# A change to a kernel

A Trainium2 kernel in raw Bass. Each change is traced through the code before it is run; then its result is given, and at the end why.

## The inputs

From the reference program:

~~~python
D_MODEL = 1024
BATCH = 1
SEQ = 256
DEPTH = 2
CHUNK = 64
Q_BLOCK = 128
EPS = 1e-6
MASK_VALUE = -1e30
TINY = 1e-30
H_A = 4
DK_A = D_MODEL // 16
DV_A = 2 * DK_A
ROT_DIM = DK_A // 4
ROPE_THETA = 500000.0
H_B = 4
DK_B = D_MODEL // 16
DV_B = D_MODEL // 16
C_WIDTH = D_MODEL // 4
CONV_WIDTH = 3
D_MIX = H_A * DV_A + H_B * DV_B + C_WIDTH
SPLIT_SIZES = (H_A * 2 * DK_A, H_A * 2 * DK_A, H_A * DV_A,
               H_B * DK_B, H_B * DK_B, H_B * DV_B, H_B * DV_B,
               C_WIDTH, C_WIDTH, C_WIDTH)
D_IN = H_A * (4 * DK_A + DV_A) + H_B * (2 * DK_B + 2 * DV_B) + 3 * C_WIDTH
N_GROUPS = 4
EXPERTS_PER_GROUP = 8
N_EXPERTS = N_GROUPS * EXPERTS_PER_GROUP
TOP_K_INNER = 2
D_EXPERT = D_MODEL // 2
MOE_BLOCK = 256
kernel_name = "hymba_style_hybrid_diffattn_hgrn2_shortconv_hmoe"
_drawn_inputs = setup_inputs
def setup_inputs(seed: int = 0) -> dict:
    key = jax.random.key(seed)
    ks = jax.random.split(key, 24)
    f32 = jnp.float32
    def nrm(k, shape, scale):
        return jax.random.normal(k, shape, f32) * scale
    def gain(k, shape):
        return 1.0 + 0.02 * jax.random.normal(k, shape, f32)
    x = jax.random.normal(ks[0], (BATCH, SEQ, D_MODEL), f32)
    offsets = jax.random.randint(ks[1], (BATCH, 1), 0, 64, dtype=jnp.int32) * CHUNK
    positions = (offsets + jnp.arange(SEQ, dtype=jnp.int32)[None, :]).astype(jnp.int32)
    return {
        "x": x,
        "positions": positions,
        "norm_mix_g": gain(ks[2], (DEPTH, D_MODEL)),
        "w_in": nrm(ks[3], (DEPTH, D_MODEL, D_IN), D_MODEL ** -0.5),
        "attn_q_norm_g": gain(ks[4], (DEPTH, DK_A)),
        "attn_k_norm_g": gain(ks[5], (DEPTH, DK_A)),
        "lambda_q1": nrm(ks[6], (DEPTH, DK_A), 0.1),
        "lambda_k1": nrm(ks[7], (DEPTH, DK_A), 0.1),
        "lambda_q2": nrm(ks[8], (DEPTH, DK_A), 0.1),
        "lambda_k2": nrm(ks[9], (DEPTH, DK_A), 0.1),
        "attn_subln_g": gain(ks[10], (DEPTH, DV_A)),
        "hgrn_lower_bounds": nrm(ks[11], (DEPTH, H_B * DK_B), 0.5),
        "hgrn_norm_g": gain(ks[12], (DEPTH, DV_B)),
        "conv_w": nrm(ks[13], (DEPTH, CONV_WIDTH, C_WIDTH), CONV_WIDTH ** -0.5),
        "w_out": nrm(ks[14], (DEPTH, D_MIX, D_MODEL), D_MIX ** -0.5),
        "norm_ffn_g": gain(ks[15], (DEPTH, D_MODEL)),
        "router_group_w": nrm(ks[16], (DEPTH, D_MODEL, N_GROUPS), D_MODEL ** -0.5),
        "router_group_b": nrm(ks[17], (DEPTH, N_GROUPS), 0.01),
        "router_expert_w": nrm(ks[18], (DEPTH, D_MODEL, N_EXPERTS), D_MODEL ** -0.5),
        "router_expert_b": nrm(ks[19], (DEPTH, N_EXPERTS), 0.01),
        "expert_w_gate": nrm(ks[20], (DEPTH, N_EXPERTS, D_MODEL, D_EXPERT), D_MODEL ** -0.5),
        "expert_w_up": nrm(ks[21], (DEPTH, N_EXPERTS, D_MODEL, D_EXPERT), D_MODEL ** -0.5),
        "expert_w_down": nrm(ks[22], (DEPTH, N_EXPERTS, D_EXPERT, D_MODEL), D_EXPERT ** -0.5),
    }
def setup_inputs(seed=0):
    import zlib
    import numpy as np
    out = dict(_drawn_inputs(seed))
    spreads = {}
    factors = {'attn_k_norm_g': 2.931,
     'hgrn_lower_bounds': 2.819,
     'hgrn_norm_g': 4.457,
     'router_group_b': 14.993,
     'router_expert_b': 10.726,
     'lambda_q2': 3.245,
     'attn_subln_g': 3.07,
     'norm_ffn_g': 3.719}
    for name, (base, spread) in spreads.items():
        noise = np.random.default_rng([zlib.crc32(name.encode()), seed]).standard_normal(out[name].shape)
        drawn = base * np.exp(spread * noise) if base else spread * noise
        out[name] = __import__('jax').numpy.asarray(drawn.astype(out[name].dtype))
    for name, factor in factors.items():
        out[name] = (out[name] * factor).astype(out[name].dtype)
    return out
~~~

## The kernel

This version passes the check below. Parts that the changes do not touch are left out, as marked.

~~~python
import math
from contextlib import ExitStack
import numpy as np
import concourse.bass as bass
from concourse import mybir
F32 = mybir.dt.float32
I32 = mybir.dt.int32
U32 = mybir.dt.uint32
ALU = mybir.AluOpType
ACT = mybir.ActivationFunctionType
AX = mybir.AxisListType.X
ds = bass.ds
P = 128
# ... lines 14 to 23 left out
    def __init__(self, sem, per, credit=0):
        self.sem, self.per, self.credit = sem, per, credit
    def after(self, turn, n):
        return turn * self.per + (n + self.credit)
class Chain:
    def __init__(self, signal, turn):
        self.own, self.turn, self.sem, self.n = signal, turn, signal.sem, 0
# ... lines 31 to 37 left out
def hybrid_trunk(nc, a, out):
    DEPTH, D = a["norm_mix_g"].shape
    SEQ = a["x"].shape[1]
    D_IN = a["w_in"].shape[2]
    TI = SEQ // P
    KT = D // P
# ... lines 44 to 59 left out
    CAP = 32
    UG = 4
    GROUPS = NE // UG
    MAXX = SEQ * NK // CAP
# ... lines 64 to 66 left out
    SLOT = 4096
# ... lines 68 to 71 left out
    with ctx:
        def sb(name, shape, dt=F32):
            return ctx.enter_context(nc.sbuf_tensor(name, shape, dt))
        def sig(name, per, credit=0):
            return Signal(ctx.enter_context(nc.semaphore(name)), per, credit)
# ... lines 77 to 79 left out
        hT = sb("hT", [P, KT, SEQ])
        mixT = hT
        ident = sb("ident", [P, P])
        before = sb("before", [P, P])
# ... lines 84 to 128 left out
        ye = u[:, 4:6, :].rearrange("p a n -> p (a n)")
        ye_last = u[:, 10, 0:2 * P]
# ... lines 131 to 133 left out
        gatT = u[:, 7, TI * P:2 * TI * P]
        gtmp_first = u[:, 8, 0:TI * P].rearrange("p (i c) -> p i c", i=TI)
        spread, spreadT = gtmp, u[:, 7, 0:TI * P]
# ... lines 137 to 190 left out
        psum = ctx.enter_context(nc.psum_tensor("psum", [P, 8, 512], F32))
        bank = [psum[:, i, :] for i in range(8)]
# ... lines 193 to 209 left out
        FIRST = [(3, IN_ROWS, 5), (2, AHEAD, IN_MAPS), (0, 1, IN_WORK), (4, XTRA, ASIDE)]
        SECOND = [(2, 3, 5), SET_C, SET_B, SET_A]
        SECOND_ODD = [(3, 2, 5)] + SECOND[1:]
        LATER = [SET_B, SET_A, SET_B, SET_A]
        LAST = [SET_C, SET_B, SET_A, SET_C]
# ... lines 215 to 220 left out
        def slot(s):
            if s == IN_MAPS:
                return maps[:, :, :].rearrange("p m n -> p (m n)")
            if s == IN_WORK:
                return work[:, 0:8, :].rearrange("p m n -> p (m n)")
            return ring[:, s, :]
        def down_tiles(s):
            if s == ASIDE:
                early = hT[:, :, :].rearrange("p (j k) t -> p j (k t)", j=2)
                return [early[:, j, :] for j in range(2)] + [x[:, j, :] for j in range(2)]
            tiles = slot(s).rearrange("p (j n) -> p j n", j=4)
# ... lines 232 to 238 left out
        pos_in, rows_in, out_done = sig("pos_in", 0), sig("rows_in", 0), sig("out_done", 0)
# ... lines 240 to 243 left out
        gain_in, params_in, router_in = sig("gain_in", 0), sig("params_in", 0), sig("router_in", 0)
        ring_full = [sig(f"ring_full{s}", 16 * loads(s, NE - 1))
# ... lines 246 to 256 stand in the diff
        sums_ok, h_ok, ht_ps, ht_sb = sig("sums_ok", 4), sig("h_ok", 2), sig("ht_ps", 8), sig("ht_sb", 8)
        rstd_ok, row_ps, row_sb = sig("rstd_ok", 1), sig("row_ps", 1), sig("row_sb", 1)
# ... lines 259 to 278 left out
        class Experts:
            def __init__(self, t, full):
                self.dve = sig(t + "dve", DVE_G, 1)
                self.gat_ok = sig(t + "gat_ok", 1)
                self.sel_ok, self.gath_ps, self.xg_ok = sig(t + "sel_ok", 1), sig(t + "gath_ps", 2), sig(t + "xg_ok", 2)
# ... lines 284 to 290 stand in the diff
        extra = Experts("x_", xring_full)
        block = ctx.enter_context(nc.Block())
        IN_TURN = [(part, i) for i in range(UG) for part in ("up", "down")]
# ... lines 294 to 301 stand in the diff
            e.wait_ge(routed.sem, routed.after(l, 1))
            settle(e)
            count = e.value_load(xinfo[0:1, l:l + 1, 0:1], min_val=0, max_val=MAXX // UG)
            prior = e.value_load(xinfo[0:1, l:l + 1, 1:2], min_val=0, max_val=DEPTH * MAXX // UG)
            return count, prior
# ... lines 307 to 310 left out
        def stream_ready(e, l, i):
            if l == 0:
                e.wait_ge(x_in[i].sem, 16)
            else:
                e.wait_ge(taken_dve.sem, taken_dve.after(l - 1, i + 1))
                e.wait_ge(taken_act.sem, taken_act.after(l - 1, i + 1))
        def rows(name):
# ... lines 318 to 322 left out
        def _(e):
# ... lines 324 to 329 left out
            def first_section(l):
# ... lines 331 to 334 left out
                for n in range(4):
                    part = slice(2 * n, 2 * n + 2)
# ... lines 337 to 349 left out
            for n, name in enumerate(("lambda_q1", "lambda_k1", "lambda_q2", "lambda_k2")):
                e.dma_start(lamv[:, n, :, :], rows(name)).then_inc(params_in.sem, 16)
            for n, name in enumerate(("attn_q_norm_g", "attn_k_norm_g")):
                e.dma_start(qkg[:, n, :, :], rows(name)).then_inc(params_in.sem, 16)
            e.dma_start(subg[:, :, :], rows("attn_subln_g")).then_inc(params_in.sem, 16)
            e.dma_start(hng[:, :, :], rows("hgrn_norm_g")).then_inc(params_in.sem, 16)
# ... lines 356 to 362 left out
            for l in range(DEPTH):
                w_out = a["w_out"][l:l + 1].rearrange("l (k p) n -> p (l k) n", k=KT)
                def part(full, s, ex, n):
                    if n < 2:
                        src = a[("expert_w_gate", "expert_w_up")[n]][l:l + 1, ds(ex, 1)].rearrange("l e (p k) n -> p (l e k n)", k=KT)
                        e.dma_start(slot(s), src).then_inc(full[s].sem, 16)
                    else:
                        src = a["expert_w_down"][l:l + 1, ds(ex, 1)].rearrange("l e (p j) n -> p (l e j) n", p=P)
                        e.dma_start(slot(s).rearrange("p (j n) -> p j n", j=4), src).then_inc(full[s].sem, 16)
                def half_down(dst, s, ex, half):
                    src = a["expert_w_down"][l:l + 1, ds(ex, 1)].rearrange("l e (p j) n -> p (l e j) n", p=P)
                    e.dma_start(dst, src[:, 2 * half:2 * half + 2, :]).then_inc(ring_full[s].sem, 16)
                def unit(full, S, turn, i, ex, at=LATER, back=2):
                    sg, su, sd = placed(l, at[i])
# ... lines 377 to 379 left out
                    e.wait_ge(S.ye_ps.sem, S.ye_ps.after(turn, i + 1 - back))
                    part(full, sd, ex, 2)
                first = l * GROUPS
                if l:
# ... lines 384 to 386 left out
                    e.wait_ge(main.ye_ps.sem, main.ye_ps.after(first, -2))
# ... lines 388 to 391 left out
                if l:
                    e.wait_ge(main.ye_ps.sem, main.ye_ps.after(first, -1))
# ... lines 394 to 404 left out
                for n, name in enumerate(("cb", "bi1")):
# ... lines 406 to 428 left out
                part(ring_full, place(l, FIRST[2][0]), 2, 0)
                part(ring_full, place(l, FIRST[2][1]), 2, 1)
# ... lines 431 to 437 stand in the diff
                e.wait_ge(gate_read.sem, gate_read.after(l, 1))
                part(ring_full, gate_slot, 4, four.index(gate_slot))
                e.wait_ge(gate_read.sem, gate_read.after(l, 2))
                part(ring_full, place(l, FIRST[1][0]), 4, 1 - four.index(gate_slot))
                e.wait_ge(main.ye_ps.sem, main.ye_ps.after(first, 1))
# ... lines 443 to 447 left out
                e.wait_ge(main.ye_ps.sem, main.ye_ps.after(first, 3))
# ... lines 449 to 455 left out
                e.wait_ge(main.ye_ps.sem, main.ye_ps.after(first + 1, 1))
# ... lines 457 to 460 left out
                count, prior = extra_groups(e, l)
                with e.If(count > 0):
                    with e.Fori(0, count) as t:
                        e.wait_ge(main.scat_ps.sem, main.scat_ps.after(l * GROUPS + GROUPS - 1, 0))
# ... lines 465 to 471 stand in the diff
                    unit(ring_full, main, last, i, (GROUPS - 1) * UG + i, LAST, 3)
                sg, su, sd = placed(l, LAST[UG - 1])
# ... lines 474 to 476 left out
                for half in range(2):
                    c = slice(half * SLOT // 2, half * SLOT // 2 + SLOT // 2)
# ... lines 479 to 493 stand in the diff
                e.wait_ge(cols_sb.sem, cols_sb.after(l, 1))
# ... lines 495 to 533 left out
            def level_masks(e, c):
# ... lines 535 to 538 left out
                for n, B in enumerate(LEVELS[1:], 1):
                    nc.gpsimd.memset(second_blocks(n, B), 1.0).then_inc(c.step(), 1)
                e.wait_ge(c.sem, c.last())
                for n, B in enumerate(LEVELS[1:], 1):
# ... lines 543 to 546 left out
                for n, B in enumerate(LEVELS[1:], 1):
# ... lines 548 to 551 left out
            nc.gpsimd.memset(ident[:, :], 0.0).then_inc(made.step(), 1)
# ... lines 553 to 560 left out
            nc.gpsimd.affine_select(out=ident[:, :], in_=ident[:, :], compare_op=ALU.not_equal, fill=1.0,
# ... lines 562 to 566 left out
            nc.gpsimd.iota(thr_cap, [[CAP, SEQ // CAP - 1]], base=CAP, channel_multiplier=0, allow_small_or_imprecise_dtypes=True).then_inc(made.step(), 1)
# ... lines 568 to 586 left out
        def _(e):
            T = nc.tensor
            for S in (main, extra):
                e.sem_inc(S.gu_ps.sem, 2)
                e.sem_inc(S.ye_ps.sem, 2)
            e.wait_ge(const_ok.sem, ONES_MADE)
            for n in range(WARM_UP):
                T.matmul(bank[7][:, 0:P], ones[:, :], ones[:, :], start=True, stop=True)
            e.wait_ge(const_ok.sem, IDENT_MADE)
            def keep_warm(turns, b):
                for n in range(turns):
                    T.matmul(bank[b][:, :], ident[:, :], h[:, 0, 0:4, :], start=True, stop=True)
            def transposed_rows(i, rows):
                for half in range(2):
                    for k in range(4):
                        last = T.transpose(bank[2 * i + half][:, k * P:k * P + P], rows[:, 4 * half + k, :], ident[:, :])
                    last.then_inc(ht_ps.sem, 1)
            def gate_transposes(S, turn, spread_too=False):
                e.wait_ge(S.gat_ok.sem, S.gat_ok.after(turn, 1))
                if spread_too:
                    for i in range(TI):
                        T.transpose(bank[7][:, i * P:i * P + P], spread[:, i, :], ident[:, :])
                for i in range(TI):
                    last = T.transpose(bank[7][:, (TI + i) * P:(TI + i) * P + P], gat[:, i, :], ident[:, :])
                last.then_inc(S.gat_ps.sem, 1)
            def gathered(S, turn):
                e.wait_ge(S.sel_ok.sem, S.sel_ok.after(turn, 1))
                for half in range(2):
                    for k in range(4):
                        for i in range(TI):
                            last = T.matmul(bank[GU_BANK[half]][:, k * P:k * P + P], h[:, i, 4 * half + k, :], sel[:, i, :],
                                            start=(i == 0), stop=(i == TI - 1))
                    last.then_inc(S.gath_ps.sem, 1)
            def last_experts(l, turn, slots, loaded):
# ... lines 621 to 630 left out
                sg, su, sd = slots[i]
                W = [slot(n).rearrange("p (k n) -> p k n", k=KT) for n in (sg, su)]
                def half_up(part, ks):
                    for k in ks:
                        for j in range(4):
                            last = T.matmul(bank[LAST_GU[part]][CAP * j:CAP * j + CAP, 0:P],
# ... lines 637 to 649 stand in the diff
                    return last
                e.wait_ge(ring_full[sg].sem, loaded(sg, i))
# ... lines 652 to 682 stand in the diff
                    expert_units(S, turn, order[0:2], slots, loaded, True)
                    gate_transposes(S, turn)
                    expert_units(S, turn, order[2:], slots, loaded, True)
                else:
                    gate_transposes(S, turn)
                    expert_units(S, turn, order, slots, loaded)
# ... lines 689 to 698 stand in the diff
                    if part == "up":
                        e.wait_ge(S.full[sg].sem, loaded(sg, i))
                        e.wait_ge(S.full[su].sem, loaded(su, i))
                        if first_group and i < 2:
                            halves = [[slot(s)[:, k * 512:k * 512 + 512] for k in range(KT)] if s != IN_ROWS else up_rows for s in (sg, su)]
                            for part in range(2):
                                for k in range(KT):
                                    if i == 0 and part == 0 and k % 4 == 0:
                                        e.wait_ge(S.xg_ok.sem, S.xg_ok.after(turn, 1 + k // 4))
                                    for j in range(4):
                                        last = T.matmul(bank[GU_BANK[i]][CAP * j:CAP * j + CAP, P * part:P * part + P],
                                                        xg[:, k, CAP * i:CAP * i + CAP], halves[part][k][:, P * j:P * j + P],
# ... lines 711 to 714 left out
                        for k in range(KT):
                            if i == 0 and k % 4 == 0:
                                e.wait_ge(S.xg_ok.sem, S.xg_ok.after(turn, 1 + k // 4))
                            for j in range(4):
                                last = T.matmul(bank[GU_BANK[i % 2]][CAP * j:CAP * j + CAP, 0:2 * P], xg[:, k, CAP * i:CAP * i + CAP],
# ... lines 720 to 726 left out
                    e.wait_ge(S.full[sd].sem, loaded(sd, i))
                    if sd == ASIDE:
                        e.wait_ge(S.full[IN_HT].sem, loaded(IN_HT, i))
                    down = down_tiles(sd)
                    for j in range(4):
                        for q in range(4):
                            last = T.matmul(bank[5][CAP * q:CAP * q + CAP, 0:2 * P], actT[i % 2][:, CAP * j:CAP * j + CAP],
                                            down[j][:, 2 * P * q:2 * P * q + 2 * P], start=(j == 0), stop=(j == 3))
                    last.then_inc(S.ye_ps.sem, 1)
            for l in range(DEPTH):
                stream_ready(e, l, 0)
# ... lines 738 to 743 left out
                def project_rows(W, name):
                    i = int(name[2])
                    for k in range(KT):
                        last = T.matmul(bank[PROJ_BANK[name]][:, :], hT[:, k, i * P:i * P + P], W[:, k, :],
                                        start=(k == 0), stop=(k == KT - 1))
                    last.then_inc(proj_ps.sem, 1)
                def project_columns(W, name, pair):
                    for c in range(2):
                        for k in range(KT):
                            c0 = pair * 256 + c * P
                            last = T.matmul(bank[PROJ_BANK[name]][:, c * SEQ:c * SEQ + SEQ], W[:, k, c0:c0 + P], hT[:, k, :],
# ... lines 755 to 841 left out
                if l == 0:
                    e.wait_ge(rows_in.sem, 32)
                    T.transpose(bank[0][:, 0:DEPTH * 8], prow, ident[0:DEPTH * 8, 0:DEPTH * 8]).then_inc(pro_pe.sem, 1)
# ... lines 845 to 905 left out
                for i in range(TI):
                    for hd in range(HB):
                        pair, hh, o = hd // 2, hd % 2, (i * HB + hd) * DB
                        last = T.matmul(bank[OB_BANK][:, o:o + DB], sT[:, hh, pair * TI + i, :],
                                        bib[:, i, hd * DB:hd * DB + DB], start=True, stop=(i == 0))
                        if i:
                            last = T.matmul(bank[OB_BANK][:, o:o + DB], far[:, hh, pair, :],
# ... lines 913 to 921 left out
                for i in range(TI):
                    for c in range(2):
                        last = T.transpose(bank[OBT_BANK][:, (c * TI + i) * P:(c * TI + i) * P + P],
                                           ob[:, i * 256 + c * P:i * 256 + c * P + P], ident[:, :])
# ... lines 926 to 928 left out
                project_out(0, (4, 5), final=True)
                oa_transposes(1)
                project_out(1, (4, 5))
                def router_logits(i):
                    if i == 0:
                        e.wait_ge(router_in.sem, 16 * (1 + 4 * DEPTH))
                    for k in range(KT):
                        if k % 4 == 0:
                            e.wait_ge(ht_sb.sem, ht_sb.after(l, 5 + 2 * i + k // 4))
                        last = T.matmul(bank[4][:, i * 64:i * 64 + NE + NG], hT[:, k, i * P:i * P + P], wr[:, l, k, :],
                                        start=(k == 0), stop=(k == KT - 1))
                    if i == TI - 1:
                        last.then_inc(log_ps.sem, 1)
                def stream_rows(i):
                    e.wait_ge(x_mixed.sem, x_mixed.after(l, 2 * i + 2))
                    transposed_rows(i, x[:, i, :].rearrange("p (c k) -> p k c", k=KT))
                stream_rows(0)
                e.wait_ge(oat_sb.sem, oat_sb.after(l, 2))
                project_out(1, (0, 1, 2, 3), final=True)
# ... lines 948 to 956 stand in the diff
                T.matmul(bank[7][:, 0:NE], ones[:, :], picks[:, 0, :], start=True, stop=False)
                T.matmul(bank[7][:, 0:NE], ones[:, :], picks[:, 1, :], start=False, stop=True).then_inc(count_ps.sem, 1)
                e.wait_ge(h_ok.sem, h_ok.after(l, 1))
                keep_warm(2, 6)
                first, second, later, final = ([placed(l, slots) for slots in group] for group in (FIRST, SECOND_ODD if l % 2 else SECOND, LATER, LAST))
# ... lines 962 to 970 left out
                count, prior = extra_groups(e, l)
                with e.If(count > 0):
                    with e.Fori(0, count) as t:
                        e.wait_ge(main.scat_ps.sem, main.scat_ps.after(l * GROUPS + GROUPS - 1, 0))
                        experts(extra, prior + t, IN_TURN, later, lambda s, i: xring_full[s].after(prior + t, 16 * (i // 2 + 1)))
                last_experts(l, l * GROUPS + GROUPS - 1, final, unit_loaded(GROUPS - 1))
        @block.scalar
        def _(e):
            A = nc.scalar.activation
            def experts(S, turn, order):
# ... lines 981 to 983 left out
                A(gatT, bank[7][:, TI * P:2 * TI * P], ACT.Copy).then_inc(S.gat_sb.sem, 1)
                expert_units(S, turn, order[ahead:])
            def last_experts(l, turn):
                S, i = main, UG - 1
                e.wait_ge(S.gat_ps.sem, S.gat_ps.after(turn, 1))
                A(gat_both, bank[7][:, :], ACT.Copy).then_inc(S.gat_sb.sem, 1)
                expert_units(S, turn, LAST_TURN)
                e.wait_ge(gate_ps.sem, gate_ps.after(l, 1))
# ... lines 992 to 1000 stand in the diff
                        e.wait_ge(S.gu_ps.sem, S.gu_ps.after(turn, i + 1))
                        A(sil[i % 2], bank[GU_BANK[i % 2]][:, 0:P], ACT.Exp, scale=-1.0).then_inc(S.gu_exp.sem, 1)
                        continue
                    e.wait_ge(S.ye_ps.sem, S.ye_ps.after(turn, i + 1))
                    for q in range(2):
                        last = A(ye[CAP * i:CAP * i + CAP, 2 * P * q:2 * P * q + 2 * P], bank[5][CAP * q:CAP * q + CAP, 0:2 * P], ACT.Copy)
                    last.then_inc(S.ye_act.sem, 1)
            for l in range(DEPTH):
                def row_squares(n, i):
                    if n:
                        e.wait_ge(sums_ok.sem, sums_ok.after(l, n))
                    A(x_junk, x[:, i, :], ACT.Square, accum_out=ssq[:, i:i + 1]).then_inc(sums_ok.sem, 1)
                def copy_out(name):
                    e.wait_ge(proj_ps.sem, proj_ps.after(l, projected(name)))
                    dst, src = u[:, ROW_OF[name], :], bank[PROJ_BANK[name]][:, :]
                    if name in ("cb", "cc", "cx"):
                        A(dst, src, ACT.Copy).then_inc(proj_sb.sem, 1)
                    else:
                        i = int(name[2])
                        A(dst, src, ACT.Copy, scale=rstd[:, i:i + 1]).then_inc(proj_sb.sem, 1)
                def decays(n):
# ... lines 1022 to 1025 left out
                    if n == 8:
                        zv, dv, gv = (t.rearrange("p (h c t) -> p h c t", c=4, t=CHUNK) for t in (Z, hg[:, D_, :], hg[:, G_, :]))
                        A(zv[:, :, 0:2, :], dv[:, :, 0:2, :], ACT.Exp, scale=-1.0)
                        A(zv[:, :, 2, :], gv[:, :, 2, :], ACT.Exp)
                        A(zv[:, :, 3, :], dv[:, :, 3, :], ACT.Exp).then_inc(z_exp.sem, 1)
                        return
                    zv, dv, gv = (t.rearrange("p (b o t) -> p b o t", o=2, t=LEVELS[n]) for t in (Z, hg[:, D_, :], hg[:, G_, :]))
                    A(zv[:, :, 0, :], dv[:, :, 0, :], ACT.Exp, scale=-1.0)
                    A(zv[:, :, 1, :], (gv if LEVELS[n] == CHUNK else dv)[:, :, 1, :], ACT.Exp).then_inc(z_exp.sem, 1)
                def qk_squares(i):
# ... lines 1036 to 1038 left out
                    A(smf[:, 0:2 * 512].rearrange("p (j n) -> p j n", j=2), qk[:, :, i, :], ACT.Square).then_inc(qk_sq.sem, 1)
                def qkt_out(i):
                    for j in range(2):
                        e.wait_ge(qkt_ps.sem, qkt_ps.after(l, 2 * i + j + 1))
                        A(qkT[:, HA * j:HA * j + HA, i * P:i * P + P], bank[QKT_BANKS[i][j]][:, :].rearrange("p (h c) -> p h c", h=HA),
                          ACT.Copy).then_inc(qkt_sb.sem, 1)
                def softmax_exp(i):
# ... lines 1046 to 1049 left out
                    for m in range(HC):
                        at, o = (m // HA, m % HA * n) if i == 0 else (m // 2, m % 2 * n)
                        last = A(sm[:, m, 0:n], bank[SCORE_BANKS[i][at]][:, o:o + n], ACT.Exp, bias=negmax[:, i * HC + m:i * HC + m + 1],
                                 scale=DK ** -0.5, accum_out=denom[:, i * HC + m:i * HC + m + 1])
                    last.then_inc(exp_ok.sem, 1)
                def wt_out(n):
                    e.wait_ge(wt_ps.sem, wt_ps.after(l, n + 1))
                    A(wT[:, 4 * n:4 * n + 4, :], bank[WT_BANK[n]][:, :].rearrange("p (h c) -> p h c", h=4), ACT.Copy).then_inc(wt_sb.sem, 1)
# ... lines 1058 to 1069 left out
                A(rstd_row[:, :], bank[6][:, 0:SEQ], ACT.Copy).then_inc(row_sb.sem, 1)
                copy_out("aq0")
                copy_out("aq1")
                if l == 0:
                    e.wait_ge(pro_dve.sem, 1)
                    A(sinb[:, :, :], ang.rearrange("p (i n) -> p i n", i=TI), ACT.Sin)
                    A(cosb[:, :, :], angc.rearrange("p (i n) -> p i n", i=TI), ACT.Sin).then_inc(pro_act.sem, 1)
                    e.wait_ge(pro_dve.sem, 3)
                    A(lbt, lbt, ACT.Exp).then_inc(pro_act.sem, 1)
                e.wait_ge(cols_sb.sem, cols_sb.after(l, 1))
                A(hg[:, Z0_, :], bq, ACT.Exp, scale=-1.0).then_inc(hg_act.sem, 1)
                e.wait_ge(hg_dve.sem, hg_dve.after(l, 1))
                A(hg[:, Z0_ + 1, :], hg[:, D_, :], ACT.Exp, scale=-1.0).then_inc(hg_act.sem, 1)
# ... lines 1083 to 1087 left out
                A(hg[:, Z0_, :], hg[:, Z0_, :], ACT.Ln, scale=1.0 / LN_CUT).then_inc(hg_act.sem, 1)
                if l == 0:
                    e.wait_ge(lam_sum.sem, 1)
                    A(lam_e, lam_s, ACT.Exp).then_inc(lam_exp.sem, 1)
# ... lines 1092 to 1115 left out
                A(egate.rearrange("p (i n) -> p i n", i=TI), bib[:, :, HB * DB:2 * HB * DB], ACT.Exp, scale=-1.0).then_inc(gate_exp.sem, 1)
# ... lines 1117 to 1125 left out
                def oat_out(i):
                    e.wait_ge(oat_ps.sem, oat_ps.after(l, i + 1))
                    A(mixT[:, 0:4, i * P:i * P + P], bank[OAT_BANK[i]][:, :].rearrange("p (h c) -> p h c", h=4), ACT.Copy).then_inc(oat_sb.sem, 1)
# ... lines 1129 to 1135 left out
                A(mixT[:, 4:6, :], bank[OBT_BANK][:, :].rearrange("p (c t) -> p c t", c=2), ACT.Copy).then_inc(obt_sb.sem, 1)
                oat_out(1)
                for i in range(TI):
                    e.wait_ge(x_mixed.sem, x_mixed.after(l, 2 * i + 2))
                    row_squares(TI + i, i)
                    A(h[:, i, :, :], x[:, i, :].rearrange("p (c k) -> p k c", k=KT), ACT.Copy).then_inc(h_ok.sem, 1)
# ... lines 1142 to 1146 left out
                A(edif, edif, ACT.Exp).then_inc(exp_e.sem, 1)
# ... lines 1148 to 1150 left out
                count, prior = extra_groups(e, l)
                with e.If(count > 0):
                    with e.Fori(0, count) as t:
                        e.wait_ge(main.scat_ps.sem, main.scat_ps.after(l * GROUPS + GROUPS - 1, 0))
# ... lines 1155 to 1157 left out
        def _(e):
# ... lines 1159 to 1223 left out
            def last_experts(l, turn):
# ... lines 1225 to 1238 left out
                e.wait_ge(c.sem, c.last())
                V.transpose(actT[i % 2].rearrange("p (j c) -> p j c", j=4),
# ... lines 1241 to 1249 stand in the diff
                for i in range(TI):
                    TS(sel[:, i, :], iota[:, :], codes[:, i:i + 1], rstd[:, i:i + 1], ALU.is_equal, ALU.mult).then_inc(c.step(), 1)
# ... lines 1252 to 1263 left out
                if spread_too:
                    TT(gat, gat, other, ALU.add).then_inc(c.step(), 1)
                    e.wait_ge(c.sem, c.last())
                    for i in range(TI):
                        last = V.tensor_copy(spread[:, i, :].rearrange("p (q s) -> p q s", q=4),
                                             gat[:, i, CAP * (UG - 1):CAP * UG].unsqueeze(1).to_broadcast([P, 4, CAP]))
# ... lines 1270 to 1272 left out
                TS(codes, codes, -float(UG * CAP), None, ALU.add).then_inc(c.step(), 1)
                for half in range(2):
                    e.wait_ge(S.gath_ps.sem, S.gath_ps.after(turn, half + 1))
                    TT(xg[:, 4 * half:4 * half + 4, :], bank[GU_BANK[half]][:, :].rearrange("p (k c) -> p k c", k=4),
                       gffn[:, l, 4 * half:4 * half + 4].unsqueeze(2).to_broadcast([P, 4, P]), ALU.mult).then_inc(S.xg_ok.sem, 1)
                if meanwhile:
                    meanwhile()
            def expert_units(S, turn, order, c):
                for part, i in order:
# ... lines 1282 to 1295 left out
                    e.wait_ge(S.ye_ps.sem, S.ye_ps.after(turn, i + 1))
                    for q in range(2, 4):
                        last = V.tensor_copy(ye[CAP * i:CAP * i + CAP, 2 * P * q:2 * P * q + 2 * P], bank[5][CAP * q:CAP * q + CAP, 0:2 * P])
                    last.then_inc(S.ye_dve.sem, 1)
            for l in range(DEPTH):
                c = Chain(dve_m, l)
                def rsqrt(dst, sums, n, between=(), plus=None):
                    other = list(between)
                    m = sums.shape[1]
                    v, vh, w = rs_v[:, 0:m], rs_h[:, 0:m], rs_w[:, 0:m]
                    if plus:
                        STT(v, sums, 1.0 / n, plus[0], ALU.mult, ALU.add).then_inc(c.step(), 1)
                        STT(vh, sums, -0.5 / n, plus[1], ALU.mult, ALU.add).then_inc(c.step(), 1)
                    else:
                        TS(v, sums, 1.0 / n, EPS, ALU.mult, ALU.add).then_inc(c.step(), 1)
                        TS(vh, sums, -0.5 / n, -0.5 * EPS, ALU.mult, ALU.add).then_inc(c.step(), 1)
# ... lines 1312 to 1326 left out
                        STT(dst, w, 1.5, dst, ALU.add, ALU.mult).then_inc(c.step(), 1)
                    e.wait_ge(c.sem, c.last())
                def take_transposed(n, gain):
                    i, half = n % 4 // 2, n % 2
                    e.wait_ge(ht_ps.sem, ht_ps.after(l, n + 1))
                    TT(hT[:, 4 * half:4 * half + 4, i * P:i * P + P], bank[n % 4][:, :].rearrange("p (k c) -> p k c", k=4),
                       gain[:, l, 4 * half:4 * half + 4].unsqueeze(2).to_broadcast([P, 4, P]), ALU.mult).then_inc(ht_sb.sem, 1)
                def mixer_norm():
                    if l == 0:
                        e.wait_ge(const_ok.sem, IDENT_MADE)
                        e.wait_ge(gain_in.sem, 16)
# ... lines 1338 to 1341 left out
                    for i in range(TI):
                        last = TS(diag[:, i, :], ident[:, :], rstd[:, i:i + 1], None, ALU.mult)
# ... lines 1344 to 1350 left out
                def residual(i):
                    for half in range(2):
                        e.wait_ge(op_ps.sem, op_ps.after(l, 2 * i + half + 1))
                        xs = x[:, i, half * 512:half * 512 + 512]
                        TT(xs, bank[2 * i + half][:, :], xs, ALU.add).then_inc(x_mixed.sem, 1)
# ... lines 1356 to 1367 left out
                def hgrn_inputs():
# ... lines 1369 to 1387 left out
                    for p in range(HP):
                        s = slice(p * SEQ, p * SEQ + SEQ)
# ... lines 1390 to 1423 left out
                def scaled(n):
# ... lines 1425 to 1432 left out
                    for hh in range(2):
                        rows = slice(64 * hh, 64 * hh + 64)
# ... lines 1435 to 1635 left out
                STT(codes, eidf, float(CAP), rank4, ALU.mult, ALU.add).then_inc(c.step(), 1)
                TS(full4, rank4, float(CAP), NO_SLOT, ALU.is_ge, ALU.mult).then_inc(c.step(), 1)
# ... lines 1638 to 1652 left out
                def extra_units():
                    TS(full4, rank4, float(CAP), NO_SLOT, ALU.is_lt, ALU.mult).then_inc(c.step(), 1)
                    e.wait_ge(c.sem, c.last())
                    TT(over, counts.unsqueeze(2).to_broadcast([P, NE, SEQ // CAP - 1]),
                       thr_cap.unsqueeze(1).to_broadcast([P, NE, SEQ // CAP - 1]), ALU.is_gt).then_inc(c.step(), 1)
# ... lines 1658 to 1675 left out
                    TS(base4, base4, float(CAP), -float(CAP), ALU.mult, ALU.add).then_inc(c.step(), 1)
# ... lines 1677 to 1690 left out
                count, prior = extra_groups(e, l)
# ... lines 1692 to 1715 left out
~~~

## The check

Each version is built for the chip and then run in the instruction-level simulator with its race detector on. The run must end, and the outputs must be finite and agree with the reference within bounds. A version can fail by a data race, a semaphore race, a deadlock, NaN or inf, wrong values, a read of memory that it has not written, or a refusal by the build. The simulator fills memory that was never written with NaN and refuses most reads of bytes that still belong to an earlier tile.

## Change 1, to the kernel above

~~~diff
--- before.py
+++ after.py
@@ -246,11 +246,12 @@
                      for s in range(R + 7)]
         masks_again = sig("masks_again", MASKS)
         up_half = [sig(f"up_half{n}", 16) for n in range(2)]
-        down_half = [sig(f"down_half{n}", 16) for n in range(2)]
+        DOWN_PARTS = ((0, 1), (2,), (3,))
+        down_part = [sig(f"down_part{n}", 16) for n in range(len(DOWN_PARTS))]
         early_part = [sig(f"early_part{n}", 16) for n in range(3)]
         gate_read = sig("gate_read", 2)
-        seed_ps = sig("seed_ps", 4)
-        gate_ps, tail_half, tail_ps = sig("gate_ps", 1), sig("tail_half", 4), sig("tail_ps", TI)
+        seed_ps = sig("seed_ps", TI)
+        gate_ps, tail_ps = sig("gate_ps", 1), sig("tail_ps", 1)
         taken_dve, taken_act = sig("taken_dve", TI), sig("taken_act", TI)
         xring_full = [sig(f"xring_full{i}", 32) for i in range(R)]
         dve_m = sig("dve_m", DVE_M)
@@ -284,7 +285,7 @@
                 self.gat_ps, self.gat_sb = sig(t + "gat_ps", 1), sig(t + "gat_sb", 1)
                 self.gu_ps, self.gu_exp, self.act_ok = sig(t + "gu_ps", 4, 2), sig(t + "gu_exp", 4), sig(t + "act_ok", 4)
                 self.ye_ps, self.ye_act, self.ye_dve = sig(t + "ye_ps", 4, 2), sig(t + "ye_act", 4), sig(t + "ye_dve", 4)
-                self.scat_ps = sig(t + "scat_ps", 4)
+                self.scat_ps = sig(t + "scat_ps", TI)
                 self.full = full
         main = Experts("m_", ring_full)
         last_dve = sig("last_dve", DVE_LAST)
@@ -294,8 +295,10 @@
         OVERLAPPED = [("up", 0), ("up", 1), ("down", 0), ("up", 2), ("down", 1), ("up", 3), ("down", 2), ("down", 3)]
         LAST_TURN = [("up", 0), ("up", 1), ("down", 0), ("up", 2), ("down", 1), ("down", 2)]
         GU_BANK = (4, 6)
-        SUM_BANK = (0, 1, 2, 3)
+        QUARTERS = 4
         LAST_GU = (6, 7)
+        def sums(i, q):
+            return bank[q][:, i * 2 * P:i * 2 * P + 2 * P]
         def settle(e):
             e.sem_inc(settled.sem, 1)
         def extra_groups(e, l):
@@ -431,7 +434,7 @@
                 e.wait_ge(log_ps.sem, log_ps.after(l, 1))
                 half_down(hT[:, :, :].rearrange("p (j k) t -> p j (k t)", j=2), IN_HT, 3, 0)
                 e.wait_ge(h_ok.sem, h_ok.after(l, 2))
-                e.wait_ge(seed_ps.sem, seed_ps.after(l, 4))
+                e.wait_ge(seed_ps.sem, seed_ps.after(l, TI))
                 half_down(x[:, :, :], ASIDE, 3, 1)
                 four, five, six, seven = (placed(l, slots) for slots in (SECOND_ODD if l % 2 else SECOND))
                 gate_slot = place(l, FIRST[0][0])
@@ -465,7 +468,7 @@
                         for i in range(UG):
                             ex = e.value_load(xinfo[0:1, l:l + 1, ds(t * UG + (2 + i), 1)], min_val=0, max_val=NE - 1)
                             unit(xring_full, extra, prior + t, i, ex)
-                        e.wait_ge(extra.scat_ps.sem, extra.scat_ps.after(prior + t, 4))
+                        e.wait_ge(extra.scat_ps.sem, extra.scat_ps.after(prior + t, TI))
                         settle(e)
                 last = l * GROUPS + GROUPS - 1
                 for i in range(UG - 1):
@@ -479,15 +482,13 @@
                     e.dma_start(slot(su)[:, c], w_up[:, c]).then_inc(up_half[half].sem, 16)
                 e.wait_ge(main.ye_ps.sem, main.ye_ps.after(last, UG - 3))
                 w_down = a["expert_w_down"][l:l + 1, NE - 1:NE].rearrange("l e (p j) n -> p (l e j n)", p=P)
-                for half in range(2):
-                    c = slice(half * SLOT // 2, half * SLOT // 2 + SLOT // 2)
-                    e.dma_start(slot(sd)[:, c], w_down[:, c]).then_inc(down_half[half].sem, 16)
+                for n, js in enumerate(DOWN_PARTS):
+                    c = slice(js[0] * SLOT // 4, (js[-1] + 1) * SLOT // 4)
+                    e.dma_start(slot(sd)[:, c], w_down[:, c]).then_inc(down_part[n].sem, 16)
             for i in range(TI):
-                for half, taken in enumerate((taken_dve, taken_act)):
-                    c = slice(half * 512, half * 512 + 512)
-                    e.wait_ge(taken.sem, taken.after(DEPTH - 1, i + 1))
-                    e.dma_start(out[0][i * P:i * P + P, c], x[:, i, c]).then_inc(out_done.sem, 16)
-            e.wait_ge(out_done.sem, 16 * 2 * TI)
+                stream_ready(e, DEPTH, i)
+                e.dma_start(out[0][i * P:i * P + P], x[:, i, :]).then_inc(out_done.sem, 16)
+            e.wait_ge(out_done.sem, 16 * TI)
         @block.gpsimd
         def _(e):
             def cleared_buffers(e, l):
@@ -637,13 +638,16 @@
                                             xg[:, k, CAP * i:CAP * i + CAP], W[part][:, k, P * j:P * j + P],
                                             start=(k == 0), stop=(k == KT - 1))
                     return last
-                def early_scatter(n):
+                def early_scatter(t, half):
                     early = CAP * (UG - 1)
-                    T.matmul(bank[SUM_BANK[n]][:, :], gatT[0:early, n // 2 * P:n // 2 * P + P], ye[0:early, n % 2 * 512:n % 2 * 512 + 512],
-                             start=False, stop=False).then_inc(S.scat_ps.sem, 1)
-                def half_down(half):
-                    e.wait_ge(down_half[half].sem, down_half[half].after(l, 16))
-                    for j in (2 * half, 2 * half + 1):
+                    for q in (2 * half, 2 * half + 1):
+                        last = T.matmul(sums(t, q), gatT[0:early, t * P:t * P + P], ye[0:early, q * 2 * P:q * 2 * P + 2 * P],
+                                        start=False, stop=False)
+                    if half:
+                        last.then_inc(S.scat_ps.sem, 1)
+                def part_down(n):
+                    e.wait_ge(down_part[n].sem, down_part[n].after(l, 16))
+                    for j in DOWN_PARTS[n]:
                         for q in range(4):
                             last = T.matmul(bank[5][CAP * q:CAP * q + CAP, 0:2 * P], actT[i % 2][:, CAP * j:CAP * j + CAP],
                                             down[j][:, 2 * P * q:2 * P * q + 2 * P], start=(j == 0), stop=(j == 3))
@@ -652,31 +656,26 @@
                 half_up(0, range(KT)).then_inc(gate_ps.sem, 1)
                 e.wait_ge(S.ye_act.sem, S.ye_act.after(turn, UG - 1))
                 e.wait_ge(S.ye_dve.sem, S.ye_dve.after(turn, UG - 1))
-                early_scatter(0)
+                early_scatter(0, 0)
                 e.wait_ge(up_half[0].sem, up_half[0].after(l, 16))
                 half_up(1, range(0, 4))
+                early_scatter(0, 1)
                 e.wait_ge(up_half[1].sem, up_half[1].after(l, 16))
                 half_up(1, range(4, KT)).then_inc(S.gu_ps.sem, 1)
-                early_scatter(1)
+                early_scatter(1, 0)
                 e.wait_ge(S.act_ok.sem, S.act_ok.after(turn, UG))
                 down = down_tiles(sd)
-                half_down(0)
-                early_scatter(2)
-                half_down(1).then_inc(S.ye_ps.sem, 1)
-                early_scatter(3)
+                part_down(0)
+                early_scatter(1, 1)
+                part_down(1)
+                part_down(2).then_inc(S.ye_ps.sem, 1)
                 e.wait_ge(S.ye_act.sem, S.ye_act.after(turn, UG))
                 e.wait_ge(S.ye_dve.sem, S.ye_dve.after(turn, UG))
-                def last_scatter(t, q, final):
-                    rows = slice(CAP * q, CAP * q + CAP)
-                    return T.matmul(bank[SUM_BANK[2 * t + q // 2]][:, q % 2 * 2 * P:q % 2 * 2 * P + 2 * P], spreadT[rows, t * P:t * P + P],
-                                    ye_last[rows, :], start=False, stop=final)
-                for t, q in ((0, 0), (0, 2), (1, 1), (1, 3)):
-                    last_scatter(t, q, False).then_inc(tail_half.sem, 1)
-                for n, (t, q) in enumerate(((0, 1), (0, 3), (1, 0), (1, 2))):
-                    e.wait_ge(tail_half.sem, tail_half.after(l, n + 1))
-                    last = last_scatter(t, q, True)
-                    if q in (2, 3):
-                        last.then_inc(tail_ps.sem, 1)
+                for t in range(TI):
+                    for q in range(QUARTERS):
+                        rows = slice(CAP * q, CAP * q + CAP)
+                        last = T.matmul(sums(t, q), spreadT[rows, t * P:t * P + P], ye_last[rows, :], start=False, stop=(t == TI - 1))
+                last.then_inc(tail_ps.sem, 1)
             def experts(S, turn, order, slots, loaded):
                 gathered(S, turn)
                 if order is OVERLAPPED:
@@ -689,10 +688,10 @@
                 e.wait_ge(S.gat_sb.sem, S.gat_sb.after(turn, 1))
                 e.wait_ge(S.ye_act.sem, S.ye_act.after(turn, 4))
                 e.wait_ge(S.ye_dve.sem, S.ye_dve.after(turn, 4))
-                for n in range(4):
-                    i, half = n // 2, n % 2
-                    T.matmul(bank[SUM_BANK[n]][:, :], gatT[:, i * P:i * P + P], ye[:, half * 512:half * 512 + 512],
-                             start=False, stop=False).then_inc(S.scat_ps.sem, 1)
+                for i in range(TI):
+                    for q in range(QUARTERS):
+                        last = T.matmul(sums(i, q), gatT[:, i * P:i * P + P], ye[:, q * 2 * P:q * 2 * P + 2 * P], start=False, stop=False)
+                    last.then_inc(S.scat_ps.sem, 1)
             def expert_units(S, turn, order, slots, loaded, first_group=False):
                 for part, i in order:
                     sg, su, sd = slots[i]
@@ -948,9 +947,12 @@
                 router_logits(0)
                 stream_rows(1)
                 router_logits(1)
-                for n in range(4):
-                    T.matmul(bank[SUM_BANK[n]][:, :], ident[:, :], x[:, n // 2, n % 2 * 512:n % 2 * 512 + 512],
-                             start=True, stop=False).then_inc(seed_ps.sem, 1)
+                def seed(i):
+                    for q in range(QUARTERS):
+                        last = T.matmul(sums(i, q), ident[:, :], x[:, i, q * 2 * P:q * 2 * P + 2 * P], start=(i == 0), stop=False)
+                    last.then_inc(seed_ps.sem, 1)
+                for i in range(TI):
+                    seed(i)
                 e.wait_ge(picks_ok.sem, picks_ok.after(l, 1))
                 T.matmul(bank[5][:, 0:TI * NE], before[:, :], picks[:, :, :], start=True, stop=False)
                 T.matmul(bank[5][:, NE:2 * NE], ones[:, :], picks[:, 0, :], start=False, stop=True).then_inc(rank_ps.sem, 1)
@@ -992,9 +994,10 @@
                 A(sil[i % 2], bank[LAST_GU[0]][:, 0:P], ACT.Exp, scale=-1.0).then_inc(S.gu_exp.sem, 1)
                 e.wait_ge(S.ye_ps.sem, S.ye_ps.after(turn, UG))
                 A(ye_last[0:P // 2, :], bank[5][0:P // 2, 0:2 * P], ACT.Copy).then_inc(S.ye_act.sem, 1)
+                e.wait_ge(tail_ps.sem, tail_ps.after(l, 1))
                 for t in range(TI):
-                    e.wait_ge(tail_ps.sem, tail_ps.after(l, t + 1))
-                    A(x[:, t, 512:1024], bank[SUM_BANK[2 * t + 1]][:, :], ACT.Copy).then_inc(taken_act.sem, 1)
+                    A(x[:, t, 512:1024].rearrange("p (q n) -> p q n", q=2), psum[:, 2:4, t * 2 * P:t * 2 * P + 2 * P],
+                      ACT.Copy).then_inc(taken_act.sem, 1)
             def expert_units(S, turn, order):
                 for part, i in order:
                     if part == "up":
@@ -1241,9 +1244,9 @@
                             actv[i % 2].rearrange("p (r j) -> p j r", j=4)).then_inc(S.act_ok.sem, 1)
                 e.wait_ge(S.ye_ps.sem, S.ye_ps.after(turn, UG))
                 V.tensor_copy(ye_last[P // 2:P, :], bank[5][P // 2:P, 0:2 * P]).then_inc(S.ye_dve.sem, 1)
+                e.wait_ge(tail_ps.sem, tail_ps.after(l, 1))
                 for t in range(TI):
-                    e.wait_ge(tail_ps.sem, tail_ps.after(l, t + 1))
-                    V.tensor_copy(x[:, t, 0:512], bank[SUM_BANK[2 * t]][:, :]).then_inc(taken_dve.sem, 1)
+                    V.tensor_copy(x[:, t, 0:512].rearrange("p (q n) -> p q n", q=2), psum[:, 0:2, t * 2 * P:t * 2 * P + 2 * P]).then_inc(taken_dve.sem, 1)
                 c.end()
             def gathered(S, turn, codes, l, c, meanwhile=None, prepare=None, spread_too=False):
                 other = gtmp_first if prepare else gtmp
~~~

### Trace

1. Hunks in order.
- Semaphores: `down_half` (2) becomes `down_part` (3), `tail_half` goes, `seed_ps` per-layer count 4→TI=2, `tail_ps` TI→1.
- `scat_ps` per turn 4→TI.
- `SUM_BANK` goes; `sums(i, q)` = `bank[q][:, i*256 : i*256+256]`, so each of banks 0 to 3 holds a quarter of both row tiles.
- Sync queue: seed wait 4→TI; extra `scat_ps` wait 4→TI; last expert's down weights in three DMAs; output as one DMA per tile after `stream_ready(e, DEPTH, i)`; `out_done` 64→32.
- PE: `early_scatter(t, half)`, the final scatter, the ordinary scatter and the seeds address `sums`.
- ACT: waits `tail_ps` once, reads `psum[:, 2:4, ...]` into `x[:, t, 512:1024]`. DVE: waits once, reads `psum[:, 0:2, ...]` into `x[:, t, 0:512]`.

2. Down DMA split. SLOT/4 = 1024. `DOWN_PARTS` gives columns 0:2048, 2048:3072, 3072:4096, each one or two `j` blocks of 1024. Each DMA adds 16 to its own semaphore once per layer, and `part_down` waits `after(l, 16)`, that is 16 at l=0 and 32 at l=1. The `j` loop runs 0,1 | 2 | 3 with `start=(j == 0)`, `stop=(j == 3)` in bank 5, as the four-block sum needs. `part_down(2)` returns the last matmul only if the hidden closing line is `return last`, which the old `half_down(1).then_inc` shows it had. Closed. The semaphore total is unchanged: +1 for the third part, −1 for `tail_half`.

3. Seeds. At i=0, q=0..3, `start=True` on bank q, columns 0:256, partitions 0 to 127. The Trainium skill (PSUM) states that such a matmul clears the bits of the whole bank on the written quadrants. At i=1, `start=False` writes columns 256:512, whose bits are now clear, so it overwrites. Stale transposes there are therefore not added. Would the i=1 seed need a start of its own? It would instead wipe tile 0's bits, so the order used is the right one. The count is 2 increments per layer, against `seed_ps.after(l, TI)`, met only when both tiles of x have been read before `half_down(x[:, :, :], ASIDE, 3, 1)` overwrites x.

4. Banks 0 to 3 before the seeds. They hold the stream-row transposes. `router_logits(1)` waits `ht_sb.after(l, 7)` and `after(l, 8)`, all eight takes of the layer, so DVE has finished reading banks 0 to 3 before the seeds. Closed.

5. Ordinary scatter: each i issues q=0..3 and one increment on the last matmul. PE matmuls complete in program order, so 1 means tile 0 is summed, 2 both. Per turn 2 = TI. Visible consumers ask `after(turn, 0)` of a later turn, or TI for the extra groups. In the last group `early_scatter(0,1)` and `early_scatter(1,1)` each add 1, total 2. Closed.

6. Early scatter coverage: calls (0,0), (0,1), (1,0), (1,1) cover tile 0 q 0..3 and tile 1 q 0..3. Operands take partitions 0:96 of `gatT` and `ye`, after `ye_act` and `ye_dve` reached UG-1. Each (tile, quarter) is added once. Good.

7. Final scatter. For q the contraction rows are 32q:32q+32, one row tile per q, and the output is bank q. For t=0: banks 0,1,2,3 from row tiles 0,1,2,3; t=1: the same pairing. Could two row tiles meet in one bank? Bank q is only written by row tile q here, which answers why `tail_half` may go. The early scatters of rows 0:96 precede `part_down` and the waits on `ye_act`/`ye_dve` of unit UG, and those waits follow completion of bank 5's matmuls, issued later than the early scatters. But is the mathematics right? Each of the old eight (t, q) pairs appears once, in the same quarter columns. Closed.

8. `stop`: only t=1 has it, in each bank. The old code likewise marked only one 256-column half of each bank. The hardware ignores `last_mm`; values do not change.

9. Evacuation operands. `psum[:, 0:2, t*256 : +256]` is [128, 2, 256], fp32, steps 512 and 1; the destination is [128, 2, 256]. One instruction may read several banks. DVE uses banks 0,1 and ACT banks 2,3, hence no conflict between the two. `tail_ps` reaches 1 at l=0 and 2 at l=1, after the last matmul. Legal.

10. Output: `stream_ready(e, DEPTH, i)` with l=2 takes the else branch and waits `taken_*.after(1, i+1)` = 3, then 4. Both halves of tile i are then in x. `out_done` 32 = 16·2. Closed.

11. Release of the sum banks to the next layer. Question: does anything keep PE off bank 0 until tile 1 has been read? At the start of l=1, PE does `stream_ready(e, l, 0)`, which waits `taken_dve` ≥ `after(0, 1)` = 1 and `taken_act` ≥ 1. Those are met when tile 0 is copied. The following transposes of tile 0's rows go by `transposed_rows(0, ...)` to `bank[2 * i + half]`, banks 0 and 1, `k * P : k * P + P` for k=0..3, all 512 columns.

12. In the old layout that wait was exact: tile 0's sums were `SUM_BANK[0]`, `SUM_BANK[1]` = banks 0, 1, and tile 1's were banks 2, 3. In the new layout DVE at t=1 reads `psum[:, 0:2, 256:512]`, banks 0 and 1. After DVE's first increment its second copy starts, while PE has been released to overwrite those same bytes by transposes k=2,3 (columns 256:512), and the bank by all of them. Only `taken_dve` ≥ 2 would order them, and that is asked by `stream_ready(e, l, 1)`.

13. Could a hidden line close it? Lines 738 to 743 are left out and unchanged. They hold the transposes of the layer's start; at l=1 a `stream_ready(e, l, 1)` ahead of tile 0's transposes would make the separate `stream_ready(e, l, 0)` pointless. `take_transposed` reads `bank[n % 4]` with n=0,1 for i=0, confirming banks 0,1 for tile 0. The ACT side is free of this: its t=1 copy reads banks 2,3, which PE reaches only with tile 1's transposes.

14. Weighing. Everything else traced closes. At the l=0→1 boundary, the DVE copy of tile 1 and the PE transposes of tile 0 have no ordering over banks 0 and 1, with both engines ready at the same moment. That is an unordered read and write, and also a bank collision. The race detector should name it before wrong values can be compared. The residual doubt is the six unseen lines. The forecast is a data race.

Verdict before the run: it fails with a data race (chance of passing: 9 in 100).

### Result

The version failed with a data race.

~~~text
PsumBankConflict: PSUM bank conflict (core 0): PE WRITE(psum) and the earlier DVE READ(psum) both use PSUM bank 0, partitions 0-31, and nothing orders them: the earlier instruction is DVE instruction #647 and engine PE is only synchronized with DVE instructions through #646.
Prior Instruction I-6289 : DVE TensorCopy out=[dt.float32@x_set+1024:[[2048, 128], [1, 512]]] in=[dt.float32@psum_set+256:[[4096, 128], [512, 2], [1, 256]]]  update:S[taken_dve]++1
Current Instruction I-2732 :  PE Matmult wait:S[taken_act]>=1 out=[dt.float32@psum_set:[[4096, 128], [1, 128]]] in=[dt.float32@ident_set:[[128, 128], [1, 128]], dt.float32@x_set:[[2048, 128], [8, 128]]] start_tensor_calc=True stop_tensor_calc=True is_transpose=True tile_size=(128, 128) tile_position=(0, 0) 
Prior Instruction Traceback:
  File
~~~

## Trying a fix

Steps 11 to 13 found it: DVE #647 reads banks 0 and 1 from column 256 (`psum_set+256`) while PE, synchronized through #646, transposes into bank 0. The repair tried here supplies `taken_dve` at TI before layer 1's first PE write; `stream_ready` itself stays per-tile for output.

~~~diff
--- before.py
+++ after.py
@@ -735,4 +735,6 @@
             for l in range(DEPTH):
                 stream_ready(e, l, 0)
+                if l:
+                    e.wait_ge(taken_dve.sem, taken_dve.after(l - 1, TI))
                 transposed_rows(0, x[:, 0, :].rearrange("p (c k) -> p k c", k=KT))
                 def section(n):
~~~

At l=1 PE now waits for `taken_dve` at 2, which the tile 1 copy itself raises, so both banks are read out before the transposes. DVE reaches that copy after `tail_ps`, already signalled by PE, so no cycle arises. ACT's tile 1 copy uses banks 2 and 3, likely guarded by an unseen `stream_ready(e, l, 1)`. A later fault in layer 1, hidden so far, is the main risk, and a modest one. Chance of passing: 88 in 100.

The patched version passed the check.

The run confirms that the race is gone and that layer 1 hid no second fault that the check finds; the patched version was not run on a chip. The patch cures the fault. It gives up the overlap of tile 0's transposes with DVE's tile 1 copy. That an unseen `stream_ready(e, l, 1)` guards banks 2 and 3 was a guess at left-out lines.

## Why change 1 failed

A write to a PSUM bank must be ordered after every earlier read by another engine of that bank in the same quadrant, whichever tile the read belongs to. The rule comes from the message and from the Trainium skill's PSUM page, by which two engines on one bank and quadrant collide with an error and wrong data. On a chip the harm comes when the accesses overlap in time, or when the transposes of k=2 and 3 write columns 256:512 before DVE has read them; nothing here prevents either. Before the change, tile 1's sums lay in banks 2 and 3.

The trace in hindsight. The forecast was right, by the right cause: steps 11 and 12 decided it.

Step 7 has one false clause: "The early scatters of rows 0:96 precede `part_down`". `early_scatter(1, 1)` is issued after `part_down(0)`; only `part_down(1)` and `part_down(2)` follow all four. Its conclusion stands, since the unit's last `ye_ps` increment comes later still.

Step 13 rested on the left-out lines at the layer's start. The message settles them: no wait there covered DVE's tile 1 copy. Step 2 calls the closing `return last` hidden, which is false: it is printed in the kernel, right after the lines 637 to 649 that stand in the diff. Its conclusion that `part_down(2)` returns the last matmul is right.

To carry over. When a change remaps which PSUM banks hold each tile's result, check every later wait that counts tiles read: the count must still cover all reads of the banks the next writer reuses, in the next loop trip too.
